# A change to a kernel

A Trainium2 kernel in raw Bass. Each change is traced through the code before it is run; then its result is given, and at the end why.

## The inputs

From the reference program:

~~~python
D_MODEL = 1024
BATCH = 1
SEQ = 512
DEPTH = 1
EPS = 1e-6
A_GROUPS = 8
A_GROUP_DIM = D_MODEL // A_GROUPS
A_WIDTH = A_GROUPS * A_GROUP_DIM
CHUNK = 128
B_HEADS = 8
B_HEAD_DIM = D_MODEL // 16
B_V_DIM = 2 * B_HEAD_DIM
QK_WIDTH = B_HEADS * 2 * B_HEAD_DIM
B_WIDTH = B_HEADS * B_V_DIM
Q_BLOCK = 128
IN_COLS = 2 * A_WIDTH + 2 * QK_WIDTH + B_WIDTH
N_GROUPS = 4
EXPERTS_PER_GROUP = 8
N_EXPERTS = N_GROUPS * EXPERTS_PER_GROUP
TOP_K = 2
D_EXPERT = D_MODEL // 4
MOE_BLOCK = 128
MEM_LEN = 256
HEAD_DIM = 64
NSA_HEADS = 8
NSA_GROUPS = 2
NSA_HPG = NSA_HEADS // NSA_GROUPS
NSA_WIDTH = NSA_HEADS * HEAD_DIM
KV_WIDTH = NSA_GROUPS * HEAD_DIM
CMP_BLOCK = 32
CMP_STRIDE = 16
CMP_HIDDEN = 256
SLC_BLOCK = 64
SLC_TOPK = 16
WINDOW = 512
NSA_Q_BLOCK = 64
FORCE = 1e6
CONV_WIDTH = 512
CONV_KSIZE = 31
MEM_HEADS = 4
MEM_HEAD_DIM = 128
MEM_WIDTH = MEM_HEADS * MEM_HEAD_DIM
N_BRANCH = 3
D_FF = -(-8 * D_MODEL // (3 * 256)) * 256
RMS_EPS = 1e-6
LN_EPS = 1e-5
def setup_inputs(seed=0):
    out = dict(first_inputs(seed))
    for name, value in second_inputs(seed + 1).items():
        if name != "x":
            out[name + "_2"] = value
    return out
def setup_inputs(seed=0):
    import zlib
    import numpy as np
    out = dict(_drawn_inputs(seed))
    spreads = {}
    factors = {'v_norm_g': 3.743,
     'b_s': 2.961,
     'q_norm_g': 4.238,
     'k_norm_g': 2.86,
     'lambda_k1': 5.195,
     'lambda_q2': 5.584,
     'sub_norm_g': 3.944,
     'b_gate': 3.786,
     'b_rg': 5.837,
     'b_re': 4.757,
     'norm_mix_2': 8.0,
     'nsa_qk_norm_2': 8.0,
     'cmp_pos_2': 46.296,
     'conv_b_2': 47.61,
     'conv_ln_g_2': 40.009,
     'conv_ln_b_2': 198.599,
     'norm_mem_2': 8.0,
     'mem_qk_norm_2': 8.0,
     'norm_ffn_2': 14.405}
    for name, (base, spread) in spreads.items():
        noise = np.random.default_rng([zlib.crc32(name.encode()), seed]).standard_normal(out[name].shape)
        drawn = base * np.exp(spread * noise) if base else spread * noise
        out[name] = __import__('jax').numpy.asarray(drawn.astype(out[name].dtype))
    for name, factor in factors.items():
        out[name] = (out[name] * factor).astype(out[name].dtype)
    return out
~~~

## The kernel

This version passes the check below. Parts that the changes do not touch are left out, as marked.

~~~python
from contextlib import ExitStack
import numpy as np
import concourse.bass as bass
from concourse import mybir
ALU = mybir.AluOpType
ACT = mybir.ActivationFunctionType
F32 = mybir.dt.float32
AX = mybir.AxisListType.X
P = 128
D = 1024
T = 512
KD = D // P
NT = T // P
HEADS1 = 8
EXPERTS, GROUPS, EPG, DFE = 32, 4, 8, 256
FE = DFE // P
MEM = 256
NCMP = T // 16 - 1
CMPF = 2
LP = 16
CONVT = 4
TAPS = 31
# ... lines 23 to 27 left out
BIG = 1e30
CH = 1024
R = 6
RS = 4
R32 = mybir.dt.float32r
# ... lines 33 to 40 left out
C0 = {}
NCHUNK = 0
for _name, _n in COUNTS:
# ... lines 44 to 59 stand in the diff
for _name, _n in SMALL:
    S0[_name] = (NSMALL, NSMALL + _n)
# ... lines 62 to 75 left out
def block_program(nc, xT, memT, stream, small, rows, outT, cT_dram, x_dram):
    with ExitStack() as ctx:
        def sb(name, shape):
            return ctx.enter_context(nc.sbuf_tensor(name, shape, F32))
        def sem(name):
            return ctx.enter_context(nc.semaphore(name))
        psum = ctx.enter_context(nc.psum_tensor("psum", [P, 8, 512], F32))
        area_at = -(-nc.sbuf_base // 32) * 32
        area = sb("area", [P, 60, 512])
        area_r = [nc.alloc_sbuf_tensor_at(f"area_r{i}", [P, 2, 512], R32, offset=area_at + 4096 * i) for i in range(30)]
        def tr(i):
            return area_r[i // 2][:, i % 2, :]
        ring = sb("ring", [P, R, CH])
# ... lines 89 to 105 stand in the diff
        den = sb("den", [P, 16])
        negm = sb("negm", [P, 16])
# ... lines 108 to 117 left out
        loads = [sem(f"ring{i}") for i in range(R)]
        weights_used = sem("weights_used")
        w_hi, w_lo = sem("w_hi"), sem("w_lo")
        x_in, params_in, mem_in = sem("x_in"), sem("params_in"), sem("mem_in")
        consts = sem("consts")
        dve_self = sem("dve_self")
        def tile(i, n=512):
            return area[:, i, 0:n]
        def flat(i, n):
            return area[:, i:i + -(-n // 512), :].rearrange("p a b -> p (a b)")[:, 0:n]
        def par(name, i=0, n=1):
            return sml[:, S0[name][0] + i:S0[name][0] + i + n]
        X0, HH1, HL1, U, K, VB, Q, SCR, PT = 40, 0, 8, 16, 24, 32, 40, 48, 56
        YAH, YAL, YBH, YBL = 48, 16, 24, 32
        GATE1, MERGED1, MGH, MGL = 40, [44, 45, 46, 47, 56, 57, 58, 59], 24, 32
        X = 0
# ... lines 134 to 140 stand in the diff
            return nc.alloc_sbuf_tensor_at(name, shape, R32, offset=area_at + 2048 * first)
# ... lines 142 to 151 left out
        before = row[:, 256:384]
# ... lines 153 to 156 left out
            st["norm" + part] = sem(f"norm_{part}")
# ... lines 158 to 163 left out
        S = lambda name: st[name]
        NB = {"n1": 0, "n2": 1, "nx": 2, "nm": 3, "nf": 4}
        for name in ("va_sq", "va_ss", "va_root", "va_out", "u_out", "z_mm", "z_out", "vb_out", "lam_e", "lam_ok",
                     "g1_act", "g1_out", "x1_out", "lg_mm", "rt_max", "rt_exp", "rt_out", "ctt", "ct_out",
                     "ct_dram_ok", "cb_in", "fb_silu", "fb_c", "fb_hid", "fb_y", "fb_add", "mrg1", "mrg2",
                     "pos_mm", "consts2", "flag_ok", "moe_done", "ht_mm", "ht_hi", "ht_lo", "ht_zero",
# ... lines 170 to 176 stand in the diff
            return [(C0["qk"] + j, (HH1, HL1), T, Q + j if j < 8 else K + j - 8,
                     par("qg") if j < 8 else kgs[:, 0:1], ones64, 1.0 / 64) for j in range(16)]
# ... lines 179 to 182 left out
        def q2_entries():
            return ([(C0["q2"] + j, (HH, HL), T, Q2 + j, kgs[:, 1:2], ones64, 1.0 / 64) for j in range(4)]
                    + [(C0["q2"] + 4 + j, (HH, HL), T, QM + j, kgs[:, 2:3], ones, 1.0 / P) for j in range(4)])
        km_tiles = area[:, KM:KM + 2, :].rearrange("p a (b n) -> p (a b) n", n=MEM)
        mem_tiles = area[:, MEMT:MEMT + 4, :].rearrange("p a (b n) -> p (a b) n", n=MEM)
# ... lines 188 to 191 left out
        x2 = area[:, X2:X2 + 2, :].rearrange("p a (g n) -> p a g n", g=2)
# ... lines 193 to 200 stand in the diff
                return lambda k: (mem_part(MEMH, k), mem_part(MEML, k))
# ... lines 202 to 223 left out
        TURNED = {"diff": (1,), "nsa": ("s", "w", "c"), "mem": (0,)}
        PRE = {"diff": "d", "nsa": "n", "mem": "m"}
# ... lines 226 to 230 left out
        def _(sp):
# ... lines 232 to 236 left out
            def segment(lo, hi, freed, less):
                turns = (hi - lo) // R
                with sp.Fori(0, turns) as t:
                    for s in range(R):
                        sp.wait_ge(freed, t * R + (lo + s - less))
                        load(t * R + (lo + s), (lo + s) % R)
                for c in range(lo + turns * R, hi):
                    sp.wait_ge(freed, c - less)
                    load(c, c % R)
            for c in range(R):
# ... lines 247 to 253 stand in the diff
            def link(ins):
                steps[0] += 1
# ... lines 256 to 261 stand in the diff
            link(nc.gpsimd.memset(ones64[0:64, 0:64], 1.0))
            link(nc.gpsimd.memset(ones64[64:128, 64:128], 1.0))
# ... lines 264 to 276 stand in the diff
            link(nc.gpsimd.memset(cmp01[:], 1.0))
            link(nc.gpsimd.affine_select(out=cmp01[:], in_=cmp01[:], compare_op=ALU.is_ge, fill=0.0, base=-31,
                                    pattern=[[P, NT], [-16, NCMP]], channel_multiplier=1))
# ... lines 280 to 283 left out
            def split(lo, hi):
                turns = (hi - lo) // 12
                with pool.Fori(0, turns) as t:
                    for j in range(12):
                        low(t * 12 + (split_no(lo) + j + 1), lo + j)
                for c in range(lo + 12 * turns, hi):
                    low(split_no(c) + 1, c)
            def low(count, c):
# ... lines 292 to 298 stand in the diff
            pool.wait_ge(S("consts2"), 1)
# ... lines 300 to 305 left out
            with pool.If(crowded == 1):
# ... lines 307 to 309 left out
                with pool.Fori(0, GROUPS) as g:
                    pool.wait_ge(S("fb_hid"), g * (EPG * FE) + 1)
# ... lines 312 to 318 stand in the diff
                pe.wait_ge(w_lo, split_no(c) + 1)
            def mm(out, lhsT, rhs, first, last):
                return nc.tensor.matmul(out, lhsT, rhs, start=first, stop=last)
            def mm3(out, lhsT, rhs, first, last):
                mm(out, lhsT[0], rhs[0], first, False)
                mm(out, lhsT[0], rhs[1], False, False)
                return mm(out, lhsT[1], rhs[0], False, last)
            def parts(c, lo, hi):
                return ring_hi[:, c % RS, lo:hi], ring_lo[:, c % RS, lo:hi]
# ... lines 328 to 350 left out
            def normed(name, entries, lag=2):
                n_e = len(entries)
                for j in range(n_e + lag):
                    if j < n_e:
                        c, base, n, _, _, _, _ = entries[j]
                        if j >= 4:
                            pe.wait_ge(S(name + "out"), j - 3)
                        by_tile(c, j % 4, rhs_of(base), n)
                    if j >= lag:
                        jj = j - lag
                        n, mat = entries[jj][2], entries[jj][5]
                        pe.wait_ge(S(name + "sq"), jj + 1)
                        if jj >= 2:
                            pe.wait_ge(S(name + "root"), jj - 1)
                        mm(psum[:, 4 + jj % 2, 0:n], mat[:], area[:, (SCR if name == "qk" else SCR2) + jj % 2, 0:n],
                           True, True).then_inc(
                            S(name + "sum"), 1)
            def attention(kind):
                units, maps = score_items(kind)
                a, nm, nt = PRE[kind], len(maps), len(TURNED[kind])
                for u in range(len(units) + 3):
                    if u < len(units):
                        h, i = units[u]
                        for mi, m in enumerate(maps):
# ... lines 375 to 385 stand in the diff
# ... lines 386 to 412 left out
            def waited(hi, lo, ready, base, do):
                def of(k):
                    if do:
                        pe.wait_ge(ready, base + k + 1)
                    return tr(hi + k), tr(lo + k)
# ... lines 418 to 424 stand in the diff
                    pe.wait_ge(S("va_out"), 4)
                token_major(C0["va"] + 4 * hf, 0, tokens(HH1, HL1), NT,
                            lambda k: pe.wait_ge(S("normout"), KD * NB["n1"] + k + 1))
            for j in range(8):
# ... lines 429 to 435 stand in the diff
# ... lines 436 to 447 left out
# ... lines 448 to 453 stand in the diff
                for j in range(4):
# ... lines 455 to 470 stand in the diff
# ... lines 471 to 623 left out
            norm_sum("nx", lambda k: tile(SCR2 + k))
# ... lines 625 to 648 left out
            for c in range(CONVT):
                if c >= 2:
                    pe.wait_ge(S("conv_u"), c - 1)
                for w in range(2):
# ... lines 653 to 669 stand in the diff
# ... lines 670 to 695 left out
            attention("nsa")
# ... lines 697 to 703 stand in the diff
            for c in range(CONVT):
                pe.wait_ge(S("ln_sq"), c + 1)
# ... lines 706 to 754 left out
        def _(act):
            def A(out, in_, f, bias=0.0, scale=1.0, accum=None):
                if accum is not None:
                    return nc.scalar.activation(out, in_, f, bias=bias, scale=scale, accum_out=accum)
                return nc.scalar.activation(out, in_, f, bias=bias, scale=scale)
            used = [0]
            def high(c):
                act.wait_ge(loads[c % R], 16 * (c // R + 1))
                A(ring_hi[:, c % RS, :], ring[:, c % R, :], ACT.Copy).then_inc(w_hi, 1)
            def follow(n):
# ... lines 765 to 778 stand in the diff
            def normed(name, entries, lag=1):
                for j in range(len(entries) + lag):
                    if j < len(entries):
                        c, _, n, _, _, _, _ = entries[j]
                        follow(c + 1)
                        if j >= 2:
                            act.wait_ge(S(name + "sum"), j - 1)
                        A(tile((SCR if name == "qk" else SCR2) + j % 2, n), psum[:, j % 4, 0:n], ACT.Square).then_inc(S(name + "sq"), 1)
                    if j >= lag:
                        jj = j - lag
                        n, inv = entries[jj][2], entries[jj][6]
                        act.wait_ge(S(name + "sum"), jj + 1)
                        if jj >= 2:
                            act.wait_ge(S(name + "out"), jj - 1)
                        A(root[:, jj % 2, 0:n], psum[:, 4 + jj % 2, 0:n], ACT.Sqrt, bias=eps[:, 0:1],
                          scale=inv).then_inc(S(name + "root"), 1)
            def attention(kind):
# ... lines 796 to 798 left out
                for u in range(len(units) + 3):
                    if u < len(units):
                        h, i = units[u]
                        for mi, m in enumerate(maps):
# ... lines 803 to 812 stand in the diff
                                        den[:, t % 16:t % 16 + 1])
                            ins.then_inc(S(a + "e"), 1)
                    if 2 <= u < len(units) + 2:
                        h, i = units[u - 2]
                        for ri, m in enumerate(TURNED[kind]):
# ... lines 818 to 823 left out
                            A(area[0:w, PTS[kind] + r % 4, 0:P * nb], psum[0:w, 4 + r % 2, 0:P * nb], ACT.Copy).then_inc(
                                S(a + "pt"), 1)
# ... lines 826 to 839 stand in the diff
# ... lines 840 to 849 left out
            for hf in range(2):
                follow(C0["vb"] + 4 * hf + 4)
                for t in range(NT):
                    A(vb[:, t, 512 * hf:512 * hf + 512], psum[:, 4 + t, :], ACT.Copy).then_inc(S("vb_out"), 1)
            normed("qk", qk_entries())
# ... lines 855 to 874 stand in the diff
# ... lines 875 to 909 left out
                    def high(p):
                        act.wait_ge(weights_used, g * CPG + (C0["moe"] + GC["w", p] + 4))
                        A(yt_hi[:, p, :].rearrange("p (a b) -> p a b", a=2),
                          psum[:, 4 + 2 * (p % 2):6 + 2 * (p % 2), :], ACT.Copy).then_inc(S("sp_yh"), 1)
# ... lines 914 to 929 left out
# ... lines 930 to 943 stand in the diff
# ... lines 944 to 960 left out
                A(tile(SCR2 + c % 2), psum[:, 5 + 2 * (c % 2), :], ACT.Sigmoid).then_inc(S("conv_sig"), 1)
# ... lines 962 to 975 left out
            norm("nm", lambda k: mem_tiles[:, k, :], lambda k: mem_sq[:, k, :], MEM,
                 ready=lambda k: act.wait_ge(mem_in, 16 * KD) if k == 0 else None, bank=0)
# ... lines 978 to 989 left out
                A(tile(SCR2 + c), tile(CV + c), ACT.Square).then_inc(S("ln_sq"), 1)
# ... lines 991 to 1021 left out
        def _(dve):
# ... lines 1023 to 1027 left out
            def link(ins):
                mark(ins)
                dve.wait_ge(dve_self, steps[0])
            def split(hi, lo, raw):
                link(V.tensor_copy(hi, raw))
                return V.tensor_tensor(lo, raw, hi.bitcast(F32), ALU.subtract)
            def norm(name, src, raw, hi, lo, gain, n=T):
                dve.wait_ge(S("normroot"), NB[name] + 1)
                link(V.reciprocal(root[:, 0, 0:n], root[:, 0, 0:n]))
                for k in range(KD):
                    ins = V.scalar_tensor_tensor(out=raw(k), in0=src(k), scalar=par(gain, k), in1=root[:, 0, 0:n],
                                                 op0=ALU.mult, op1=ALU.mult)
                    if hi is not None:
                        link(ins)
                        ins = split(hi(k), lo(k), raw(k))
                    ins.then_inc(S("normout"), 1)
            def normed(name, entries, dst, between=None):
                for j, (c, _, n, to, gain, _, _) in enumerate(entries):
                    dve.wait_ge(S(name + "root"), j + 1)
                    r = root[:, j % 2, 0:n]
                    link(V.reciprocal(r, r))
                    V.scalar_tensor_tensor(out=dst(j, to), in0=psum[:, j % 4, 0:n], scalar=gain, in1=r,
                                           op0=ALU.mult, op1=ALU.mult).then_inc(S(name + "out"), 1)
                    if between is not None:
# ... lines 1052 to 1064 stand in the diff
            def attention(kind, between=None):
                units, maps = score_items(kind)
                a, nm, nt = PRE[kind], len(maps), len(TURNED[kind])
                for u in range(len(units) + 1):
                    if u < len(units):
                        h, i = units[u]
                        for mi, m in enumerate(maps):
                            t = u * nm + mi
                            n = att_map(kind, h, i, m)[2]
# ... lines 1074 to 1089 stand in the diff
                                src = s
                            V.tensor_reduce(neg, src, AX, ALU.max, negate=True).then_inc(S(a + "nm"), 1)
                    if u >= 1:
                        h, i = units[u - 1]
                        for mi, m in enumerate(maps):
# ... lines 1095 to 1113 left out
                            else:
                                V.tensor_scalar(p, p, d, None, ALU.mult).then_inc(S(a + "p"), 1)
                    if between is not None:
# ... lines 1117 to 1123 stand in the diff
            V.tensor_scalar(kgs[:, 3:4], par("subg"), 1.0 - LAM_INIT, None, ALU.mult).then_inc(S("lam_ok"), 1)
            lam = row[:, ROWS["lam"][0]:ROWS["lam"][1]].rearrange("p (a b n) -> p a b n", a=2, b=2)
# ... lines 1126 to 1133 stand in the diff
                    dve.wait_ge(S("va_sq"), 4 * hf + t + 1)
# ... lines 1135 to 1153 left out
            dve.wait_ge(S("lam_e"), 2)
# ... lines 1155 to 1171 stand in the diff
                    dve.wait_ge(S("g1_act"), 2 * m + j + 1)
                    dve.wait_ge(weights_used, C0["merge1"] + 4 * m + 3 + j)
# ... lines 1174 to 1187 left out
            def first_hot(out, src, mx, w, order):
                link(V.tensor_tensor(out, src, bc(mx, w), ALU.is_equal))
# ... lines 1190 to 1196 stand in the diff
            gl, el = L[:, :, 0:GROUPS], L[:, :, GROUPS:36]
# ... lines 1198 to 1329 left out
            norm("nx", lambda k: tile(X + k), lambda k: tile(SCR2 + k), lambda k: tr(HH + k), lambda k: tr(HL + k),
                 "normmix")
            normed("kv", kv_entries(), lambda j, to: tile(to))
# ... lines 1333 to 1335 left out
            for kv in range(2):
                dve.wait_ge(S("kv_x2"), 4 * kv + 4)
                for g in range(2):
                    src = x2[:, kv, g, :].rearrange("p (n l) -> p l n", l=8)
                    for lh in range(2):
# ... lines 1341 to 1354 stand in the diff
                s = slice(NCMP * g, NCMP * g + NCMP)
                V.scalar_tensor_tensor(out=kc[64 * g:64 * g + 64, 0:NCMP], in0=psum[0:64, 4, s],
                                       scalar=par("nsag", 1)[0:64, :], in1=root[0:64, 0, s],
                                       op0=ALU.mult, op1=ALU.mult).then_inc(S("cmp_out"), 1)
# ... lines 1359 to 1366 stand in the diff
                V.scalar_tensor_tensor(out=tile(CV + c), in0=psum[:, 6, :], scalar=-1.0 / (CONVT * P), in1=tile(CV + c),
                                       op0=ALU.mult, op1=ALU.add).then_inc(S("ln_d"), 1)
# ... lines 1369 to 1374 left out
                V.tensor_tensor(tile(CV + c), tile(CV + c), root[:, 0, :], ALU.mult).then_inc(S("ln_n"), 1)
# ... lines 1376 to 1418 left out
def cols(v):
    return v.reshape(-1, P).T
def layout(a):
    g = lambda n: np.asarray(a[n])[0]
    w_in, w2in = g("w_in"), g("w_in_2")
    wg, ua, ub = tiles_by_m(g("w_gate")), tiles_by_m(g("w_up_a")), tiles_by_m(g("w_up_b"))
    order = [0, 4, 1, 5, 2, 6, 3, 7]
    wq = w2in[:, 0:512].reshape(D, 8, 64)[:, order].reshape(D, 512)
    kv = w2in[:, 512:1280]
# ... lines 1428 to 1434 left out
    parts = [token_major(w_in[:, 1024:2048], 512, 2), tiles_by_m(w_in[:, 0:1024]),
             token_major(w_in[:, 4096:5120], 512, 2), tiles_by_m(w_in[:, 2048:4096]),
             np.stack([wg[:8], wg[8:], ua, ub], 1).reshape(32, P, CH), tiles_by_m(g("w_out"))]
# ... lines 1438 to 1452 left out
    parts += [tiles_by_m(g("w_out_2")), ff[:2 * FH], down[:FH], ff[2 * FH:], down[FH:]]
# ... lines 1454 to 1465 stand in the diff
        g("cmp_pos_2").reshape(2, LP, P).transpose(2, 0, 1).reshape(P, -1)], 1)
# ... lines 1467 to 1482 left out
~~~

## The check

Each version is built for the chip and then run in the instruction-level simulator with its race detector on. The run must end, and the outputs must be finite and agree with the reference within bounds. A version can fail by a data race, a semaphore race, a deadlock, NaN or inf, wrong values, a read of memory that it has not written, or a refusal by the build. The simulator fills memory that was never written with NaN and refuses most reads of bytes that still belong to an earlier tile. The race detector takes semaphore waits and drains, with what follows from them, as order. Queue order serves between TensorE's matmuls and transposes, except in the row-tile case below; on another engine it does not order a compute instruction's write after an earlier compute instruction's read, whatever the distance. It also counts as data races, when nothing orders them, two engines on one PSUM bank and 32-partition quadrant, reads included; two matmuls from different row tiles of one tiling mode into one bank and quadrant; and two Pool instructions in which different Q7 cores both read or both write the same 16 partitions, the cores being counted from each operand's start partition. A wait on an engine's compute instruction covers its earlier compute instructions. Most reads of SBUF or PSUM bytes last written under another tensor's name are refused, padding included.

## Change 1, to the kernel above

~~~diff
--- before.py
+++ after.py
@@ -44,16 +44,17 @@
     C0[_name] = NCHUNK
     NCHUNK += _n
 MOE0, MOE1 = C0["moe"], C0["moe"] + EXPERTS * CPE
+CMP0, CMP1 = C0["cmp"], C0["cmp"] + 8
 def split_no(c):
-    return c if c < MOE0 else c - (MOE1 - MOE0)
+    return c if c < MOE0 else c - (MOE1 - MOE0) - (CMP1 - CMP0 if c >= CMP1 else 0)
 GC = {}
 _c = 0
 for _k, _p in SEQ:
     GC[_k, _p] = _c
     _c += 8 if _k == "h" else 4
-SMALL = [("norm1", 8), ("gv", 8), ("qg", 1), ("kg", 1), ("subg", 1), ("bgate", 16), ("norm2", 8),
+SMALL = [("ws", 8 * P), ("norm1", 8), ("gv", 8), ("qg", 1), ("kg", 1), ("subg", 1), ("bgate", 16), ("norm2", 8),
          ("normmix", 8), ("nsag", 4), ("convw", CONVT * TAPS), ("convb", 4), ("lng", 4), ("lnb", 4),
-         ("normmem", 8), ("memg", 2), ("normffn", 8), ("ws", 8 * P), ("wr", 8 * 36), ("wg", 8 * 24),
+         ("normmem", 8), ("memg", 2), ("normffn", 8), ("wr", 8 * 36), ("wg", 8 * 24),
          ("cw2", 4 * 64), ("pos", 2 * LP)]
 S0 = {}
 NSMALL = 0
@@ -89,17 +90,20 @@
         high_at = -(-nc.sbuf_base // 32) * 32
         ring_hi = ctx.enter_context(nc.sbuf_tensor("ring_hi", [P, RS, CH], R32))
         ring_lo = ctx.enter_context(nc.sbuf_tensor("ring_lo", [P, RS, CH], R32))
+        small_at = -(-nc.sbuf_base // 32) * 32
         sml = sb("sml", [P, NSMALL])
+        slopes = nc.alloc_sbuf_tensor_at("slopes", [P, HEADS1, P], R32, offset=small_at + 4 * S0["ws"][0])
         row = sb("row", [P, NROWS])
         ones = sb("ones", [P, P])
         ones64 = sb("ones64", [P, P])
         ident = sb("ident", [P, P])
-        dist = sb("dist", [P, 512])
-        diagneg = sb("diagneg", [P, P])
+        dist = ctx.enter_context(nc.sbuf_tensor("dist", [P, 512], R32))
+        diagbig = ctx.enter_context(nc.sbuf_tensor("diagbig", [P, P], R32))
         cmpneg = sb("cmpneg", [P, NT, NCMP])
         cmp01 = sb("cmp01", [P, NT, NCMP])
         root = sb("root", [P, 2, 512])
         eps = sb("eps", [P, 2])
+        pick = sb("pick", [P, 15])
         kgs = sb("kgs", [P, 4])
         lamt = sb("lamt", [P, 8])
         lamp = sb("lamp", [P, 2, 64])
@@ -134,7 +138,7 @@
         VA = K
         HF, HG, CBT = 48, 8, 16
         HH, HL, Q2, QM, KSW, KM, VM, VSW, UP, CV, ON, OM = 8, 16, 24, 28, 32, 34, 36, 38, 40, 4, 0, 40
-        SCR2, PT2, KVC, X2, XP, XPH, XPL, MEMT, MEMH, MEML = 45, 53, 57, 55, 0, 4, 28, 24, 28, 4
+        SCR2, PT2, KVC, X2, XP, MEMT, MEMH, MEML = 45, 53, 57, 55, 0, 24, 28, 4
         ONH, ONL, CVH, CVL, OMH, OML, GATE2 = 24, 28, 32, 36, 45, 49, 53
         X3, FFH, FFL, AH, AL, SIL, RAW = 8, 16, 0, 24, 35, 46, 50
         def rounded(name, first, shape):
@@ -170,7 +174,7 @@
                      "sp_sel", "sp_t", "sp_selT", "sp_c", "sp_cs", "sp_g", "sp_ga", "sp_gd", "sp_silu", "sp_hid",
                      "sp_T", "sp_hT", "sp_yh", "sp_yl", "sp_s", "sp_x", "vm_out",
                      "vsw_out", "gn_mm", "gn_act", "kv_raw", "kv_x2", "kv_xp", "cmp_gelu", "cmp_mm", "cmp_out", "cmp_root",
-                     "conv_sig", "conv_out", "conv_u", "ln_sum", "ln_d", "ln_sq", "ln_root", "ln_n", "ln_out",
+                     "conv_sig", "conv_out", "conv_pool", "on_rec", "on_bc", "on_norm", "ya_split", "conv_u", "ln_sum", "ln_d", "ln_sq", "ln_root", "ln_n", "ln_out",
                      "g2_act", "g2_out", "x3_out", "ff_silu", "ff_out", "fin", "xf_out", "br_split", "x_spilled", "g2_on", "stored"):
             st[name] = sem(name)
         def qk_entries():
@@ -193,8 +197,6 @@
         NW = LP * 2 * NCMP
         xp_raw = [flat(XP + 2 * kv, NW) for kv in range(2)]
         xp = [w.rearrange("p (l g n) -> p l g n", l=LP, g=2) for w in xp_raw]
-        def window_part(base, kv):
-            return area_r[base // 2 + kv][:].rearrange("p a b -> p (a b)")[:, 0:NW]
         upad = flat(UP, CONVT * (T + TAPS - 1)).rearrange("p (c n) -> p c n", c=CONVT)
         def rhs_of(pair):
             if pair is None:
@@ -247,7 +249,9 @@
                 load(c, c)
             segment(R, MOE0 + R, w_lo, R - 1)
             segment(MOE0 + R, MOE1 + R, weights_used, R - 1)
-            segment(MOE1 + R, NCHUNK, w_lo, R - 1 + MOE1 - MOE0)
+            segment(MOE1 + R, CMP0 + R, w_lo, R - 1 + MOE1 - MOE0)
+            segment(CMP0 + R, CMP1 + R, weights_used, R - 1)
+            segment(CMP1 + R, NCHUNK, w_lo, R - 1 + MOE1 - MOE0 + CMP1 - CMP0)
         @block.gpsimd
         def _(pool):
             steps = [0]
@@ -256,6 +260,8 @@
                 ins.then_inc(consts, 1)
                 pool.wait_ge(consts, steps[0])
             link(nc.gpsimd.memset(ones[:], 1.0))
+            link(nc.gpsimd.memset(pick[:], 0.0))
+            link(nc.gpsimd.memset(pick[:, 7:8], 1.0))
             link(nc.gpsimd.memset(eps[:, 0:1], EPS))
             link(nc.gpsimd.memset(eps[:, 1:2], LN_EPS))
             link(nc.gpsimd.memset(ones64[:], 0.0))
@@ -264,13 +270,16 @@
             link(nc.gpsimd.memset(ident[:], 0.0))
             link(nc.gpsimd.affine_select(out=ident[:], in_=ident[:], compare_op=ALU.not_equal, fill=1.0, base=0,
                                     pattern=[[-1, P]], channel_multiplier=1))
-            link(nc.gpsimd.iota(dist[:], pattern=[[-1, 512]], base=384, channel_multiplier=1,
+            far, diag = tile(PT), tile(PT + 1, P)
+            link(nc.gpsimd.iota(far, pattern=[[-1, 512]], base=384, channel_multiplier=1,
                                 allow_small_or_imprecise_dtypes=True))
-            link(nc.gpsimd.affine_select(out=dist[:], in_=dist[:], compare_op=ALU.is_ge, fill=BIG, base=384,
-                                    pattern=[[-1, 512]], channel_multiplier=1))
-            link(nc.gpsimd.memset(diagneg[:], 0.0))
-            link(nc.gpsimd.affine_select(out=diagneg[:], in_=diagneg[:], compare_op=ALU.is_ge, fill=-BIG, base=0,
-                                    pattern=[[-1, P]], channel_multiplier=1))
+            link(nc.gpsimd.affine_select(out=far, in_=far, compare_op=ALU.is_ge, fill=BIG, base=384,
+                                         pattern=[[-1, 512]], channel_multiplier=1))
+            link(nc.gpsimd.tensor_copy(dist[:], far))
+            link(nc.gpsimd.memset(diag, 0.0))
+            link(nc.gpsimd.affine_select(out=diag, in_=diag, compare_op=ALU.is_ge, fill=BIG, base=0,
+                                         pattern=[[-1, P]], channel_multiplier=1))
+            link(nc.gpsimd.tensor_copy(diagbig[:], diag))
             link(nc.gpsimd.memset(cmpneg[:], 0.0))
             link(nc.gpsimd.affine_select(out=cmpneg[:], in_=cmpneg[:], compare_op=ALU.is_ge, fill=-BIG, base=-31,
                                     pattern=[[P, NT], [-16, NCMP]], channel_multiplier=1))
@@ -292,7 +301,22 @@
                 pool.wait_ge(w_hi, count)
                 nc.gpsimd.tensor_tensor(ring_lo[:, c % RS, :], ring[:, c % R, :], ring_hi[:, c % RS, :].bitcast(F32),
                                         ALU.subtract).then_inc(w_lo, 1)
-            split(0, MOE0)
+            split(0, C0["vb"] + RS)
+            pool.wait_ge(S("z_mm"), 8)
+            for h in range(HEADS1):
+                link(nc.gpsimd.tensor_scalar(slopes[:, h, :], ident[:], -2.0 ** (-(h + 1)), None, ALU.mult))
+            split(C0["vb"] + RS, C0["merge1"] + RS)
+            pool.wait_ge(S("do"), 4 * HEADS1)
+            heads = area[0:8, PT + 2:PT + 4, :].rearrange("p a (b n) -> p (a b) n", n=P)
+            link(nc.gpsimd.memset(heads, 0.0))
+            nc.gpsimd.affine_select(out=heads, in_=heads, compare_op=ALU.not_equal, fill=1.0, base=0,
+                                    pattern=[[-1, HEADS1], [0, P]], channel_multiplier=1).then_inc(S("on_rec"), 1)
+            pool.wait_ge(S("dt"), 4 * HEADS1)
+            for k in range(KD):
+                link(nc.gpsimd.tensor_copy(tr(YAH + k), tile(U + k)))
+                nc.gpsimd.tensor_tensor(tr(YAL + k), tile(U + k), tr(YAH + k).bitcast(F32), ALU.subtract).then_inc(
+                    S("ya_split"), 1)
+            split(C0["merge1"] + RS, MOE0)
             pool.wait_ge(S("z_out"), 8)
             nc.gpsimd.iota(slot, pattern=[[1, SLOTS]], base=0, channel_multiplier=0,
                            allow_small_or_imprecise_dtypes=True).then_inc(S("consts2"), 1)
@@ -312,7 +336,22 @@
                     for e in range(EPG):
                         pool.dma_start(tile(CBT + e), cT_dram[bass.ds(g * EPG + e, 1), :].partition_broadcast(
                             P).rearrange("p a n -> p (a n)")).then_inc(S("cb_in"), 16)
-            split(MOE1, NCHUNK)
+            split(MOE1, CMP0)
+            split(CMP1, C0["merge2"] + RS)
+            pool.wait_ge(S("conv_u"), CONVT)
+            for s in range(2 * TAPS):
+                tap, c = divmod(s, 2)
+                c += 2
+                src, w = upad[:, c, tap:tap + T], par("convw", c * TAPS + tap)
+                if tap == 0:
+                    ins = nc.gpsimd.tensor_scalar(tile(CV + c), src, w, par("convb", c), ALU.mult, ALU.add)
+                else:
+                    term = tile(KVC + s % 2)
+                    pool.wait_ge(S("conv_pool"), s - 1)
+                    link(nc.gpsimd.tensor_scalar(term, src, w, None, ALU.mult))
+                    ins = nc.gpsimd.tensor_tensor(tile(CV + c), tile(CV + c), term, ALU.add)
+                ins.then_inc(S("conv_pool"), 1)
+            split(C0["merge2"] + RS, NCHUNK)
         @block.tensor
         def _(pe):
             def wait_chunk(c):
@@ -375,11 +414,13 @@
                             t = u * nm + mi
                             q, k, n = att_map(kind, h, i, m)
                             if t >= 4:
-                                pe.wait_ge(S(a + ("nm" if kind == "diff" else "e")), t - 3)
+                                pe.wait_ge(S(a + "e"), t - 3)
                             masked = kind == "nsa" and m != "c"
-                            ins = mm(psum[:, t % 4, 0:n], q, k, True, not masked)
+                            ins = mm(psum[:, t % 4, 0:n], q, k, True, not masked and kind != "diff")
                             if masked:
-                                ins = mm(psum[:, t % 4, n - P:n], ident[:], diagneg[:], False, True)
+                                ins = mm(psum[:, t % 4, n - P:n], slopes[:, 0, :], diagbig[:], False, True)
+                            if kind == "diff":
+                                ins = mm(psum[:, t % 4, 0:n], slopes[:, h, :], dist[:, 512 - n:512], False, True)
                             ins.then_inc(S(a + "s"), 1)
                     if 2 <= u < len(units) + 2:
                         h, i = units[u - 2]
@@ -418,7 +459,7 @@
                 return of
             def tokens(hi, lo):
                 return lambda k, t: (tr(hi + k)[:, P * t:P * t + P], tr(lo + k)[:, P * t:P * t + P])
-            pe.wait_ge(consts, 3)
+            pe.wait_ge(consts, 5)
             norm_sum("n1", lambda k: tile(SCR + k))
             for hf in range(2):
                 if hf:
@@ -429,7 +470,7 @@
                 if j >= 4:
                     pe.wait_ge(S("u_out"), j - 3)
                 by_tile(C0["u"] + j, 4 + j % 4, rhs_of((HH1, HL1)))
-            pe.wait_ge(consts, 17)
+            pe.wait_ge(consts, 21)
             pe.wait_ge(S("va_out"), 8)
             va = flat(VA, NT * D).rearrange("p (t n) -> p t n", t=NT)
             for g in range(8):
@@ -448,6 +489,7 @@
             pe.wait_ge(S("vb_out"), 8)
             normed("qk", qk_entries())
             pe.wait_ge(S("qkout"), 16)
+            pe.wait_ge(consts, 21 + HEADS1)
             attention("diff")
             for m in range(KD):
                 c, b = C0["merge1"] + 4 * m, 4 * (m % 2)
@@ -455,16 +497,20 @@
                     if m == 0 and j == 2:
                         for h in range(8):
                             pe.wait_ge(S("onsq"), h + 1)
-                            if h >= 2:
-                                pe.wait_ge(S("onroot"), h - 1)
-                            mm(psum[:, 6 + h % 2, :], ones[:], tile(PT + h % 2), True, True).then_inc(S("onsum"), 1)
-                        pe.wait_ge(S("onroot"), 8)
+                            mm(psum[0:8, 6, :], pick[:, 7 - h:15 - h], tile(PT + h % 2), h == 0, h == 7).then_inc(
+                                S("onsum"), 1)
+                        pe.wait_ge(S("on_rec"), 2)
+                        for h in range(8):
+                            if h >= 4:
+                                pe.wait_ge(S("on_norm"), h - 3)
+                            mm(psum[:, 4 + h % 4, :], area[0:8, PT + 2 + h // 4, P * (h % 4):P * (h % 4) + P],
+                               root[0:8, 0, :], True, True).then_inc(S("on_bc"), 1)
                     if m >= 2:
                         pe.wait_ge(S("g1_act") if j < 2 else S("g1_out"), 2 * (m - 2) + j % 2 + 1)
                     if m == 0 and j == 2:
-                        pe.wait_ge(S("onout"), 15)
+                        pe.wait_ge(S("ya_split"), 8)
                     if m == 0 and j == 3:
-                        pe.wait_ge(S("onout"), 16)
+                        pe.wait_ge(S("onout"), 8)
                     by_tile(c + j, b + j, rhs_of(((HH1, HL1), (HH1, HL1), (YAH, YAL), (YBH, YBL))[j]))
             for m in range(KD):
                 if m >= 4:
@@ -653,17 +699,16 @@
                     by_tile(C0["conv"] + 2 * c + w, 4 + 2 * (c % 2) + w, rhs_of((HH, HL)))
             cw2 = sml[:, S0["cw2"][0]:S0["cw2"][1]].rearrange("p (k f n) -> p k f n", k=2, f=CMPF)
             for kv in range(2):
-                pe.wait_ge(S("kv_xp"), kv + 1)
+                pe.wait_ge(S("kv_xp"), 4 * kv + 4)
                 for q in range(4):
-                    c = C0["cmp"] + 4 * kv + q
-                    wait_chunk(c)
+                    c = CMP0 + 4 * kv + q
+                    pe.wait_ge(loads[c % R], 16 * (c // R + 1))
                     for l in range(4):
                         for f in range(CMPF):
-                            ins = mm3(psum[:, 2 * kv + f, 0:2 * NCMP],
-                                      parts(c, 256 * l + P * f, 256 * l + P * f + P),
-                                      tuple(window_part(b, kv)[:, 2 * NCMP * (4 * q + l):2 * NCMP * (4 * q + l + 1)]
-                                            for b in (XPH, XPL)),
-                                      q == 0 and l == 0, q == 3 and l == 3)
+                            ins = mm(psum[:, 2 * kv + f, 0:2 * NCMP],
+                                     ring[:, c % R, 256 * l + P * f:256 * l + P * f + P],
+                                     xp_raw[kv][:, 2 * NCMP * (4 * q + l):2 * NCMP * (4 * q + l + 1)],
+                                     q == 0 and l == 0, q == 3 and l == 3)
                     ins.then_inc(weights_used, 1)
             pe.wait_ge(S("conv_u"), CONVT)
             pe.wait_ge(S("cmp_gelu"), 4)
@@ -697,7 +742,8 @@
             pe.wait_ge(S("nov"), 4)
             attention("mem")
             pe.wait_ge(S("mov"), 4)
-            pe.wait_ge(S("conv_out"), CONVT * TAPS)
+            pe.wait_ge(S("conv_out"), 2 * TAPS)
+            pe.wait_ge(S("conv_pool"), 2 * TAPS)
             for c in range(CONVT):
                 ins = mm(psum[:, 6, :], ones[:], tile(CV + c), c == 0, c == CONVT - 1)
             ins.then_inc(S("ln_sum"), 1)
@@ -765,14 +811,16 @@
                 for q in range(used[0] + 1, n + 1):
                     act.wait_ge(weights_used, q)
                     c = q - 1 + RS
-                    if c < MOE0 or MOE1 <= c < NCHUNK:
+                    if c < MOE0 or MOE1 <= c < CMP0 or CMP1 <= c < NCHUNK:
                         high(c)
                 used[0] = max(used[0], n)
-            def norm(name, src, sq, n=T, ready=None, bank=7):
+            def norm(name, src, sq, n=T, ready=None, bank=7, then=None):
                 for k in range(KD):
                     if ready is not None:
                         ready(k)
                     A(sq(k), src(k), ACT.Square).then_inc(S("normsq"), 1)
+                if then is not None:
+                    then()
                 act.wait_ge(S("normsum"), NB[name] + 1)
                 A(root[:, 0, 0:n], psum[:, bank, 0:n], ACT.Sqrt, bias=eps[:, 0:1], scale=1.0 / D).then_inc(
                     S("normroot"), 1)
@@ -803,10 +851,12 @@
                             t = u * nm + mi
                             n = att_map(kind, h, i, m)[2]
                             act.wait_ge(S(a + "nm"), t + 1)
-                            if t >= 8 and kind != "diff" and m != "c":
+                            if t >= 8 and kind == "diff":
+                                act.wait_ge(S("dt"), (t - 8) // 2 + 1)
+                            elif t >= 8 and m != "c":
                                 act.wait_ge(S(a + "t"), t - 7)
                             p = tile(SCRS[kind] + t % 8, n)
-                            if kind == "diff" or m == "c":
+                            if m == "c":
                                 ins = A(p, p, ACT.Exp, negm[:, t % 16:t % 16 + 1], 1.0, den[:, t % 16:t % 16 + 1])
                             else:
                                 ins = A(p, psum[:, t % 4, 0:n], ACT.Exp, negm[:, t % 16:t % 16 + 1], 1.0,
@@ -826,14 +876,15 @@
                     if u >= 3 and (u - 3) % per == per - 1:
                         grp = (u - 3) // per
                         act.wait_ge(S(a + "o"), u - 2)
+                        if kind == "mem" and grp == 0:
+                            act.wait_ge(S("conv_pool"), 2 * TAPS)
                         A(tile(OUT[kind] + grp), psum[:, 6 + grp % 2, :], ACT.Copy).then_inc(S(a + "ov"), 1)
             act.dma_start(sml[:], small).then_inc(params_in, 16)
             act.dma_start(row[:], rows.partition_broadcast(P).rearrange("p a n -> p (a n)")).then_inc(params_in, 16)
-            act.wait_ge(consts, 3)
+            act.wait_ge(consts, 5)
             norm("n1", lambda k: tile(X0 + k), lambda k: tile(SCR + k),
-                 ready=lambda k: act.wait_ge(x_in, 16 * KD) if k == 0 else None)
-            for c in range(RS):
-                high(c)
+                 ready=lambda k: act.wait_ge(x_in, 16 * KD) if k == 0 else None,
+                 then=lambda: [high(c) for c in range(RS)])
             for hf in range(2):
                 follow(C0["va"] + 4 * hf + 4)
                 for t in range(NT):
@@ -855,20 +906,17 @@
             act.wait_ge(S("lam_e"), 1)
             A(lamt[:, 2:4], lamt[:, 0:2], ACT.Exp).then_inc(S("lam_e"), 1)
             attention("diff")
-            for j in range(9):
-                if j < 8:
-                    act.wait_ge(S("dov"), j + 1)
-                    if j >= 2:
-                        act.wait_ge(S("onsum"), j - 1)
-                    A(tile(PT + j % 2), tile(Q + j), ACT.Square).then_inc(S("onsq"), 1)
-                if j >= 1:
-                    follow(C0["merge1"] + 2)
-                    act.wait_ge(S("onsum"), j)
-                    if j >= 3:
-                        act.wait_ge(S("onout"), 2 * (j - 2))
-                    A(root[:, (j - 1) % 2, :], psum[:, 6 + (j - 1) % 2, :], ACT.Sqrt, eps[:, 0:1], 1.0 / P).then_inc(
-                        S("onroot"), 1)
-            act.wait_ge(S("onout"), 16)
+            for j in range(8):
+                act.wait_ge(S("dov"), j + 1)
+                if j == 0:
+                    act.wait_ge(S("do"), 4 * HEADS1)
+                if j >= 2:
+                    act.wait_ge(S("onsum"), j - 1)
+                A(tile(PT + j % 2), tile(Q + j), ACT.Square).then_inc(S("onsq"), 1)
+            follow(C0["merge1"] + 2)
+            act.wait_ge(S("onsum"), 8)
+            A(root[0:8, 0, :], psum[0:8, 6, :], ACT.Sqrt, eps[0:8, 0:1], 1.0 / P).then_inc(S("onroot"), 1)
+            act.wait_ge(S("onout"), 8)
             for m in range(KD):
                 if m >= 2:
                     act.wait_ge(S("mrg1"), m - 1)
@@ -930,14 +978,15 @@
             with act.Else():
                 gathered()
             act.wait_ge(S("moe_done"), 1)
-            for k in range(KD):
-                act.dma_start(mem_tiles[:, k, :], memT[k]).then_inc(mem_in, 16)
+            used[0] = MOE1
+            def loads2():
+                for c in range(RS):
+                    high(MOE1 + c)
+                for k in range(KD):
+                    act.dma_start(mem_tiles[:, k, :], memT[k]).then_inc(mem_in, 16)
+            norm("nx", lambda k: tile(X + k), lambda k: tile(SCR2 + k), then=loads2)
             for k in range(KD):
                 act.dma_start(x_dram[k], tile(X + k)).then_inc(S("x_spilled"), 16)
-            used[0] = MOE1
-            for c in range(RS):
-                high(MOE1 + c)
-            norm("nx", lambda k: tile(X + k), lambda k: tile(SCR2 + k))
             follow(C0["vsw"] + 2)
             for t in range(NT):
                 A(vsw[:, t, :], psum[:, t, 0:256], ACT.Copy).then_inc(S("vsw_out"), 1)
@@ -1052,13 +1101,13 @@
                         between(j)
             def conv_taps(lo, hi):
                 for s in range(lo, hi):
-                    tap, c = divmod(s, CONVT)
+                    tap, c = divmod(s, 2)
                     src = upad[:, c, tap:tap + T]
                     w = par("convw", c * TAPS + tap)
                     if tap == 0:
                         ins = V.tensor_scalar(tile(CV + c), src, w, par("convb", c), ALU.mult, ALU.add)
                     else:
-                        dve.wait_ge(S("conv_out"), s - CONVT + 1)
+                        dve.wait_ge(S("conv_out"), s - 1)
                         ins = V.scalar_tensor_tensor(out=tile(CV + c), in0=src, scalar=w, in1=tile(CV + c),
                                                      op0=ALU.mult, op1=ALU.add)
                     ins.then_inc(S("conv_out"), 1)
@@ -1074,16 +1123,9 @@
                             s, p = psum[:, t % 4, 0:n], tile(SCRS[kind] + t % 8, n)
                             neg = negm[:, t % 16:t % 16 + 1]
                             dve.wait_ge(S(a + "s"), t + 1)
-                            if t >= 8 and kind == "diff":
-                                dve.wait_ge(S("dt"), (t - 8) // 2 + 1)
                             if t >= 8 and m == "c":
                                 dve.wait_ge(S("nt"), t - 7)
-                            if kind == "diff":
-                                slope = 2.0 ** (-(h + 1))
-                                link(V.scalar_tensor_tensor(out=p, in0=dist[:, 512 - n:512], scalar=-slope, in1=s,
-                                                            op0=ALU.mult, op1=ALU.add))
-                                src = p
-                            elif m == "c":
+                            if m == "c":
                                 link(V.tensor_tensor(p, s, cmpneg[:, i, :], ALU.add))
                                 src = p
                             else:
@@ -1117,7 +1159,8 @@
                         between(u)
             maps_gate = {"c": 0, "s": 1, "w": 2}
             dve.wait_ge(params_in, 32)
-            dve.wait_ge(consts, 17)
+            norm("n1", lambda k: tile(X0 + k), lambda k: tile(SCR + k), lambda k: tr(HH1 + k), lambda k: tr(HL1 + k),
+                 "norm1")
             V.tensor_scalar(kgs[:, 0:1], par("kg"), 0.125, None, ALU.mult).then_inc(S("lam_ok"), 1)
             V.tensor_scalar(kgs[:, 1:2], par("nsag"), 0.125, None, ALU.mult).then_inc(S("lam_ok"), 1)
             V.tensor_scalar(kgs[:, 2:3], par("memg"), float(P) ** -0.5, None, ALU.mult).then_inc(S("lam_ok"), 1)
@@ -1126,8 +1169,7 @@
             link(V.tensor_tensor(lamp[:], lam[:, :, 0, :], lam[:, :, 1, :], ALU.mult))
             V.tensor_reduce(lamt[:, 0:2], lamp[:], AX, ALU.add).then_inc(S("lam_e"), 1)
             dve.wait_ge(S("lam_ok"), 4)
-            norm("n1", lambda k: tile(X0 + k), lambda k: tile(SCR + k), lambda k: tr(HH1 + k), lambda k: tr(HL1 + k),
-                 "norm1")
+            dve.wait_ge(consts, 21)
             va = flat(VA, NT * D).rearrange("p (t n) -> p t n", t=NT)
             for hf in range(2):
                 for t in range(NT):
@@ -1155,17 +1197,14 @@
             link(V.tensor_tensor(lamt[:, 5:6], lamt[:, 3:4], lamt[:, 2:3], ALU.subtract))
             link(V.tensor_scalar(lamt[:, 4:5], lamt[:, 5:6], -LAM_INIT, None, ALU.add))
             attention("diff")
-            split(tr(YAH), tr(YAL), tile(U)).then_inc(S("onout"), 1)
-            for j in range(8):
-                dve.wait_ge(S("onroot"), j + 1)
-                link(V.reciprocal(root[:, j % 2, :], root[:, j % 2, :]))
-                link(V.scalar_tensor_tensor(out=tile(Q + j), in0=tile(Q + j), scalar=kgs[:, 3:4], in1=root[:, j % 2, :],
-                                            op0=ALU.mult, op1=ALU.mult))
-                if j < 7:
-                    link(split(tr(YBH + j), tr(YBL + j), tile(Q + j)))
-                    split(tr(YAH + j + 1), tr(YAL + j + 1), tile(U + j + 1)).then_inc(S("onout"), 2)
-                else:
-                    split(tr(YBH + j), tr(YBL + j), tile(Q + j)).then_inc(S("onout"), 1)
+            dve.wait_ge(S("onroot"), 1)
+            V.reciprocal(root[0:8, 0, :], root[0:8, 0, :]).then_inc(S("on_rec"), 1)
+            for h in range(8):
+                dve.wait_ge(S("on_bc"), h + 1)
+                V.scalar_tensor_tensor(out=tile(Q + h), in0=tile(Q + h), scalar=kgs[:, 3:4], in1=psum[:, 4 + h % 4, :],
+                                       op0=ALU.mult, op1=ALU.mult).then_inc(S("on_norm"), 1)
+                dve.wait_ge(S("on_norm"), h + 1)
+                split(tr(YBH + h), tr(YBL + h), tile(Q + h)).then_inc(S("onout"), 1)
             for m in range(KD):
                 g = [tile(GATE1 + (2 * m + j) % 4) for j in range(2)]
                 for j in range(2):
@@ -1190,7 +1229,7 @@
                 link(V.tensor_tensor(out, out, order.unsqueeze(1).to_broadcast([P, NT, w]), ALU.mult))
                 link(V.tensor_reduce(rs[:, 9, :], out, AX, ALU.max))
                 link(V.tensor_tensor(out, out, bc(rs[:, 9, :], w), ALU.is_equal))
-            order = dist[:, 384 - 100:384 - 100 + EXPERTS]
+            order = dist[:, 384 - 100:384 - 100 + EXPERTS].bitcast(F32)
             br = row[:, ROWS["br"][0]:ROWS["br"][1]].unsqueeze(1).to_broadcast([P, NT, 36])
             dve.wait_ge(S("lg_mm"), 1)
             link(V.tensor_tensor(L, psum[:, 6, 0:144].rearrange("p (t n) -> p t n", t=NT), br, ALU.add))
@@ -1341,14 +1380,13 @@
                         ins = V.tensor_tensor(xp[kv][:, 8 * lh:8 * lh + 8, g, :], src[:, :, lh:lh + NCMP],
                                               pos[:, kv, 8 * lh:8 * lh + 8].unsqueeze(2).to_broadcast([P, 8, NCMP]),
                                               ALU.add)
-                        link(ins)
-                split(window_part(XPH, kv), window_part(XPL, kv), xp_raw[kv]).then_inc(
-                    S("kv_xp"), 1)
+                        ins.then_inc(S("kv_xp"), 1)
             for c in range(CONVT):
                 dve.wait_ge(S("conv_sig"), c + 1)
                 V.tensor_tensor(upad[:, c, TAPS - 1:TAPS - 1 + T], tile(SCR2 + c % 2), psum[:, 4 + 2 * (c % 2), :],
                                 ALU.mult).then_inc(S("conv_u"), 1)
             dve.wait_ge(S("conv_u"), CONVT)
+            conv_taps(0, 22)
             dve.wait_ge(S("cmp_root"), 1)
             link(V.reciprocal(root[0:64, 0, 0:2 * NCMP], root[0:64, 0, 0:2 * NCMP]))
             for g in range(2):
@@ -1359,8 +1397,8 @@
             norm("nm", lambda k: mem_tiles[:, k, :], lambda k: mem_tiles[:, k, :], lambda k: mem_part(MEMH, k),
                  lambda k: mem_part(MEML, k), "normmem", MEM)
             normed("km", km_entries(), lambda j, to: km_tiles[:, j, :])
-            normed("q2", q2_entries(), lambda j, to: tile(to), between=lambda j: conv_taps(8 * j, 8 * j + 8))
-            attention("nsa", between=lambda u: conv_taps(64 + 2 * u, min(64 + 2 * u + 2, CONVT * TAPS)))
+            normed("q2", q2_entries(), lambda j, to: tile(to), between=lambda j: conv_taps(22 + j, 23 + j))
+            attention("nsa", between=lambda u: conv_taps(30 + u, min(31 + u, 2 * TAPS)))
             attention("mem")
             dve.wait_ge(S("ln_sum"), 1)
             for c in range(CONVT):
@@ -1454,12 +1492,12 @@
     stream = np.concatenate(parts, 0)
     two = lambda v: np.concatenate([v, v])[:, None]
     small = np.concatenate([
-        cols(g("norm1_g")), g("v_norm_g").T, two(g("q_norm_g")), two(g("k_norm_g")), g("sub_norm_g")[:, None],
+        g("w_s").transpose(2, 0, 1).reshape(P, -1), cols(g("norm1_g")), g("v_norm_g").T, two(g("q_norm_g")), two(g("k_norm_g")), g("sub_norm_g")[:, None],
         cols(g("b_gate")), cols(g("norm2_g")), cols(g("norm_mix_2")),
         np.concatenate([g("nsa_qk_norm_2"), g("nsa_qk_norm_2")], 1).T,
         g("conv_w_2").reshape(TAPS, CONVT, P).transpose(2, 1, 0).reshape(P, -1), cols(g("conv_b_2")),
         cols(g("conv_ln_g_2")), cols(g("conv_ln_b_2")), cols(g("norm_mem_2")), g("mem_qk_norm_2").T,
-        cols(g("norm_ffn_2")), g("w_s").transpose(2, 0, 1).reshape(P, -1),
+        cols(g("norm_ffn_2")),
         np.concatenate([g("w_rg"), g("w_re")], 1).reshape(KD, P, 36).transpose(1, 0, 2).reshape(P, -1),
         wgn.reshape(KD, P, 24).transpose(1, 0, 2).reshape(P, -1),
         g("cmp_w2_2").reshape(2, CMPF, P, 64).transpose(2, 0, 1, 3).reshape(P, -1),
~~~

### Trace

1. Hunks in order.
 - CMP0/CMP1 and `split_no`: the eight cmp chunks leave the hi/lo split. "ws" moves to the front of SMALL and `layout`.
 - `slopes` (R32) is laid over the ws columns of `sml`. `dist` and `diagbig` become R32, and `pick` [P,15] is new.
 - XPH, XPL and `window_part` go; semaphores conv_pool, on_rec, on_bc, on_norm and ya_split arrive.
 - `segment`: three ranges after MOE1.
 - Pool: more constants (consts 17 to 21), slopes, `heads`, the YA split, half of the convolution.
 - PE: the diff bias by matmul, the output norm via `pick`/`heads` in banks 4-7, cmp in plain fp32.
 - Act: `then` hooks, exp from PSUM, waits on dt and conv_pool.
 - DVE: n1 earlier, the bias dropped, `conv_taps` over two channels with an early `conv_taps(0, 22)`.

2. Constants. Counting links: ones 1, pick 2-3, eps 4-5, ones64 6-8, ident 9-10, dist 11-13, diagbig 14-16, cmpneg 17-18, cmp01 19-20. The old total of 17 against 16 printed old links means one more in the omitted lines, hence 21. `consts, 5` therefore covers ones and eps. Slopes bring it to 29, which is `21 + HEADS1`.

3. Slopes. ws starts at column 0, so `small_at + 4 * S0["ws"][0]` is the start of `sml`. Pool overwrites it after `z_mm` 8, when the reads of ws by TensorE are over, provided the omitted increment is one per group. All 8×128 columns are written as `slopes` before PE reads them. -2^-(h+1) and distances up to 511 are short values, and BIG times a slope stays hugely negative. The values are sound.

4. Diff scores. At t=0 PE runs two matmuls into bank 0, DVE takes the max, act exps after "nm" 1. At t=4 PE waits e≥1, so bank 0 has been read by both. At t=8 act waits dt≥1 before overwriting SCR+0; at t=63 it waits dt≥28. negm slot t%16 is rewritten only after ds t+1, which implies exp t-4. Does act's dt wait close a cycle? Unit u-4 is transposed at PE trip u-2, before the scores of unit u, so it does not.

5. Output norm. Slice `pick[:,7-h:15-h]` puts the one in column h: 0 for h=0, 7 for h=7. Bank 6 was last copied by act before onsq. on_rec collects one Pool and one DVE increment and the only wait is for 2, the total, so both are required. `on_bc` h=4 waits on_norm≥1 before reusing bank 4; bank 6 at h=2 comes after Sqrt through on_rec. `heads` (tiles 58-59) waits do≥32, after the last pt reads. Merge bank 4 at m=1 comes after onout 8. The chain is complete.

6. YA split. YAH is tiles 48-55, the SCR tiles, and Pool waits dt≥32. YAL overlays U in place, elementwise, after the link on the copy. PE waits ya_split 8 and Pool supplies eight. Chunks up to merge1+3 are split before Pool blocks, and PE needs only merge1 and merge1+1 before its norm, so no stall arises.

7. Chunk accounting. A load at c in CMP0+R..CMP1+R-1 waits weights_used≥c-5, meaning chunk c-6 was used by PE. Beyond that, w_lo≥c-5-moe-8 names chunk c-6 after the new `split_no`. `follow` skips high on cmp chunks. kv_xp counts 4 per kv, matching `4 * kv + 4`. These agree.

8. Convolution counts. DVE does 22 steps, then 8 in q2 (22..29), then 32 in nsa to reach 62; Pool does 62. Pool's term slot s%2 is reused after conv_pool≥s-1. UP is protected from OM by act's conv_pool wait. The counts are right.

9. The places of the accumulators. CV = 4, so channels 0 and 1 are tiles 4 and 5, Pool's are 6 and 7. The map also has MEML = 4, and the memory low part is KD×MEM = 2048 columns, four tiles, 4-7. `norm("nm", ...)` on DVE takes `lambda k: mem_part(MEML, k)` as its `lo`. Before the change the first tap was in `normed("q2", ...)`, after nm and km, so the overlap was sequential.

10. Is that still so? For Pool: its taps start after `split(CMP1, C0["merge2"] + RS)`, whose last high needs weights_used up to merge2. If the memory projections precede merge2 in the stream, PE has finished with MEML by then. The stream order is in omitted lines, but nothing printed contradicts it.

11. For DVE: `conv_taps(0, 22)` stands right after `dve.wait_ge(S("conv_u"), CONVT)`. Step s=0 writes tile 4, s=1 writes tile 5, s=21 is tap 10 of channel 1. Only later comes `norm("nm", ...)`. There `split(hi(k), lo(k), raw(k))` writes `lo`, an R32 tensor, into the bytes from tile 4: with two 256-column parts per tile, k=0..3 fill tiles 4 and 5. The eleven taps of each channel are lost.

12. Does a line move the sums away or restart them? The next step is s=22, `divmod(22, 2)` = tap 11, channel 0, so not the tap==0 branch. It executes `in1=tile(CV + c)`, reading tile 4 through `area` although its bytes were last written through the R32 name. No write to `area` tile 4 lies between. The body of `mem_part` is omitted, but the base 4 and the eight 256-column parts are printed. Order is not the trouble: the linked reciprocals after step 21 cover it, so no DVE data race precedes the read.

13. Forecast. Waits, counts and the new PSUM use hold in the printed lines. The certain fault is that tiles 4-5 hold normalised memory when tap 11 reads them as convolution sums. The read crosses tensor names and should be refused at that instruction, before the wrong sums reach an output; wrong values is the second possibility.

Verdict before the run: it reads memory that it has not written, or goes out of bounds (chance of passing: 6 in 100).

### Result

The version read memory that it had not written, or went out of bounds.

~~~text
RuntimeError: Attempt to read data for sbuf tensor area (id: 6) accessed memory that's potentially conflicting with
  - area_r2_51 (line 86, 
~~~

## Trying a fix

Steps 9, 11 and 12 found this: `area_r2` starts at byte 4096*2, so it spans tiles 4-5, where `MEML` = 4 meets `CV` = 4. The cut message names `area` as reader. `MEML` must avoid tiles 4-7; `XP`'s tiles 0-3 are spent by then.

~~~diff
--- before.py
+++ after.py
@@ -139,5 +139,5 @@
         HF, HG, CBT = 48, 8, 16
         HH, HL, Q2, QM, KSW, KM, VM, VSW, UP, CV, ON, OM = 8, 16, 24, 28, 32, 34, 36, 38, 40, 4, 0, 40
-        SCR2, PT2, KVC, X2, XP, MEMT, MEMH, MEML = 45, 53, 57, 55, 0, 24, 28, 4
+        SCR2, PT2, KVC, X2, XP, MEMT, MEMH, MEML = 45, 53, 57, 55, 0, 24, 28, 0
         ONH, ONL, CVH, CVL, OMH, OML, GATE2 = 24, 28, 32, 36, 45, 49, 53
         X3, FFH, FFL, AH, AL, SIL, RAW = 8, 16, 0, 24, 35, 46, 50
~~~

The memory low parts land in tiles 0-3, so tiles 4-5 keep their sums. DVE's wait on `cmp_root` likely orders those writes after TensorE's last read of `XP`. `ON` = 0 is written only after TensorE's later nsa products, likely past the memory projections. The remaining risk is a left-out user of tiles 0-3, such as `mem_sq`, or a second fault in the later convolution or attention steps. Chance of passing: 85 in 100.

The patched version passed the check.

The pass confirms that low halves in tiles 0 to 3 leave the early sums intact and that the check finds no second fault; the patched version was not run on a chip. This is a cure, and it gives up neither the early taps nor an overlap. That `cmp_root` orders the new writes after TensorE's reads of `XP`, and that the memory projections precede `ON`, were guesses at left-out lines, marked likely; the detector reported no race.

## Why change 1 failed

The deciding rule, from the check's text, is that most reads of SBUF or PSUM bytes last written under another tensor's name are refused. The instruction is not named; tap 11 of channel 0 is likely the first reader. In the kernel before change 1 the first tap ran inside `normed("q2", ...)`, after nm and km. On a chip the same bytes would be overwritten, so eleven taps of two channels would be lost; not run.

The trace in hindsight. The forecast was right, by the true cause. The deciding steps 9, 11 and 12 hold. The message settles the doubt left by the unprinted body of `mem_part`: the low half was written through the `area_r` tensors. Step 10, on Pool's tiles 6 and 7, rested on the left-out stream order; the patched version leaves Pool's code as it was, but with `MEML` at 0 that overlap is gone too, so its pass does not test the point. Steps 2 and 3 inferred one unseen constant link and an unseen `z_mm` increment.

To carry over. When work on an accumulator is moved earlier in a kernel that places its tiles by hand, list every tensor that overlays those tiles and check that none is written, and that none still has a read to come of what it holds, between the first write of the sums and their last read.
